# A change to a kernel

A Trainium2 kernel in raw Bass. Each change is traced through the code before it is run; then its result is given, and at the end why.

## The inputs

From the reference program:

~~~python
D_MODEL = 2048
BATCH = 1
SEQ = 256
DEPTH = 2
BRANCH_W = D_MODEL // 2
N_BRANCH = 4
CHUNK = 64
EPS = 1e-6
GDN_HEADS = 8
GDN_DK = BRANCH_W // GDN_HEADS
GDN_CONV = 4
GDN_QKV = 3 * BRANCH_W
HGRN_HEADS = 8
HGRN_DK = BRANCH_W // HGRN_HEADS
S5_GROUP = 16
S5_GROUPS = BRANCH_W // S5_GROUP
S5_STATE = 64
RET_HEADS = 8
RET_DK = BRANCH_W // RET_HEADS
ROPE_BASE = 10000.0
MAX_START = 4096
GATE_COLS = N_BRANCH * D_MODEL
SPLIT_SIZES = (GDN_QKV, GDN_HEADS, GDN_HEADS, BRANCH_W,
               BRANCH_W, BRANCH_W, BRANCH_W, BRANCH_W,
               BRANCH_W, BRANCH_W,
               BRANCH_W, BRANCH_W, BRANCH_W, BRANCH_W,
               GATE_COLS)
N_IN = sum(SPLIT_SIZES)
kernel_name = 'hybrid_gdn_hgrn2_s5_retention_gated_merge'
~~~

The reference program's inputs, by name, type and shape:

~~~text
x: float32 [1, 256, 2048]
positions: int32 [1, 256]
norm_w: float32 [2, 2048]
w_in: float32 [2, 2048, 22544]
gdn_conv_w: float32 [2, 3072, 4]
gdn_a_log: float32 [2, 8]
gdn_dt_bias: float32 [2, 8]
gdn_norm_w: float32 [2, 128]
hgrn_lb_logits: float32 [2, 1024]
hgrn_norm_w: float32 [2, 128]
s5_lambda_re: float32 [2, 64, 64]
s5_lambda_im: float32 [2, 64, 64]
s5_log_dt: float32 [2, 64]
s5_b_re: float32 [2, 64, 64, 16]
s5_b_im: float32 [2, 64, 64, 16]
s5_c_re: float32 [2, 64, 16, 64]
s5_c_im: float32 [2, 64, 16, 64]
s5_d: float32 [2, 1024]
s5_glu_w: float32 [2, 1024, 1024]
s5_glu_b: float32 [2, 1024]
w_branch: float32 [2, 4, 1024, 2048]
w_out: float32 [2, 2048, 2048]
final_norm_w: float32 [2048]
~~~

## The kernel

This version passes the check below. Parts that the changes do not touch are left out, as marked.

~~~python
import math
from contextlib import ExitStack
import numpy as np
import concourse.bass as bass
from concourse import mybir
P = 128
D_MODEL, SEQ, DEPTH = 2048, 256, 2
BRANCH_W = D_MODEL // 2
UNITS = BRANCH_W // P
KT = D_MODEL // P
KB = BRANCH_W // P
EPS = 1e-6
# ... lines 13 to 38 left out
DMA_LOW = (6, 7, 8, 9, 10, 16, 18, 20, 22)
# ... lines 40 to 49 left out
RAW_USES = UNITS * USES + POST_SLOTS // RING
SPLITS = RAW_USES * RING
# ... lines 52 to 64 left out
def lows_made(n, i):
    same = [j for j in DMA_LOW if j % 2 == i % 2]
    return n * len(same) + same.index(i) + 1
def highs_negated(n, i):
    return n * len(DMA_LOW) + DMA_LOW.index(i) + 1
# ... lines 70 to 101 left out
    ahead = (np.arange(SEQ)[None, :] - i[:, None])[:, None, :]
# ... lines 103 to 121 left out
def trunk_kernel(nc, A, out):
# ... lines 123 to 126 left out
    with ctx:
# ... lines 128 to 156 left out
        ident, upto, neg_upto, after, mask_dt, mask_ds = (sq[:, a, :] for a in range(6))
# ... lines 158 to 173 left out
        vec = sb("vec", [P, V_ROWS])
# ... lines 175 to 207 left out
        gk2, gq2 = (tt[:, 2 * n:2 * n + 2, :].rearrange("p a n -> p (a n)") for n in range(2))
# ... lines 209 to 269 left out
        squares_in, consts_in, pos_in, x_out = (
            sem("squares_in"), sem("consts_in"), sem("pos_in"), sem("x_out"))
# ... lines 272 to 283 left out
        vec_rowsT, vec_ready = sem("vec_rowsT"), sem("vec_ready")
        s5_rows_ready, s5_rowsT, s5_par_ready = sem("s5_rows_ready"), sem("s5_rowsT"), sem("s5_par_ready")
        x_scaled, x_half, x_summed, x_weighed, final_ready, final_act, final_w_in = (
            sem("x_scaled"), sem("x_half"), sem("x_summed"), sem("x_weighed"), sem("final_ready"), sem("final_act"),
            sem("final_w_in"))
# ... lines 289 to 330 left out
        def _(sp):
            for c in range(CHUNKS):
                sp.dma_start(x_tok[:, 1, c * WIDE:(c + 1) * WIDE], XV[:, 1, c * WIDE:(c + 1) * WIDE]).then_inc(x_in[c], 16)
            sp.dma_start(sq[:, :, :], A["c_squares"]).then_inc(squares_in, 16)
            for l in range(DEPTH):
# ... lines 336 to 347 left out
                for u in range(UNITS):
                    base = r0 + u * USES
                    for i in range(HALVES):
# ... lines 351 to 357 left out
                        if i - RING in DMA_LOW:
# ... lines 359 to 391 left out
            sp.wait_ge(x_out, 16 * CHUNKS)
        @block.gpsimd
        def _(pool):
            pool.sem_inc(pj_read, 2)
            pool.sem_inc(split_used, RING)
            for s in raw_used + [ga_r, gb_r, ha_r, ra_r, sa_r, gdn_qkv_used, hgrn_used, ret_used, s5_used,
                                 bc_used, params_used]:
                pool.sem_inc(s, 1)
            def add_raw(i, n):
                if lows_made(n, i) > 1:
                    pool.wait_ge(low_landed[i % 2], 16 * (lows_made(n, i) - 1))
                pool.wait_ge(high_negated, highs_negated(n, i))
                pool.dma_start(w_lo[i % RING][:, OWN:, :], raw_w[i % RING][:, OWN:, :], accum_op=ALU.add).then_inc(
                    low_landed[i % 2], 16)
            def s5_matrices(n):
                l, u = n // UNITS, n % UNITS
                n1 = n + 1
                pool.wait_ge(bc_used, n1)
                for a, name in enumerate(("s5_b_re", "s5_b_im")):
                    for j in range(ST):
                        pool.dma_start(b_raw[:, a, j, :], A[name][ds(l, 1), ds(u * (2 * ST) + 2 * j, 2), :, :]
                                       .rearrange("l g p c -> (l g p) c")).then_inc(bc_in, 16)
                for a, name in enumerate(("s5_c_re", "s5_c_im")):
# ... lines 415 to 420 stand in the diff
                for a, (b, m) in enumerate(((0, 0), (1, 1), (0, 1), (1, 0))):
                    nc.gpsimd.tensor_tensor(b_t[:, a], b_raw[:, b], scale[m], ALU.mult)
                cview = bc_pad[:, 2:4, :].rearrange("p n (g s) -> p n g s", g=2)
                for a in range(2):
                    nc.gpsimd.tensor_tensor(
                        cview[:, a], c_raw[:, a, :].unsqueeze(1).to_broadcast([P, 2, S5_STATE]),
                        cmask[:, a, :].rearrange("p (g s) -> p g s", g=2), ALU.mult)
                pool.drain()
                bview = bc_pad[:, 0:2, :].rearrange("p n (j g c) -> p n j g c", j=ST, g=2)
                for g in range(2):
                    rows_g = slice(64 * g, 64 * g + 64)
                    nc.gpsimd.tensor_tensor(bview[rows_g, 0, :, g, :], b_t[rows_g, 0], b_t[rows_g, 1],
                                            ALU.subtract)
                    nc.gpsimd.tensor_tensor(bview[rows_g, 1, :, g, :], b_t[rows_g, 2], b_t[rows_g, 3],
                                            ALU.add)
                pool.drain().then_inc(bc_padded, 1)
            for l in range(DEPTH):
                l1 = l + 1
                pool.wait_ge(params_used, l1)
                rows = [(V_NORM, A["norm_w"][ds(l, 1), :], 16), (V_LB0, A["hgrn_lb_logits"][0:1, :], 8),
                        (V_LB1, A["hgrn_lb_logits"][1:2, :], 8), (V_S5D, A["s5_d"][ds(l, 1), :], 8),
                        (V_GLUB, A["s5_glu_b"][ds(l, 1), :], 8), (V_GNW, A["gdn_norm_w"][ds(l, 1), :], 1),
                        (V_HNW, A["hgrn_norm_w"][ds(l, 1), :], 1)]
                for r, src, n in rows:
                    pool.dma_start(vec_rows[r:r + n, :], src.rearrange("l (t p) -> (l t) p", p=P)).then_inc(
                        vec_in, 16)
                if l == 0:
                    pool.wait_ge(ms_ready, 1)
                    nc.gpsimd.tensor_tensor(x_rs[:, :], x_rs[:, :], mhalf[:, 0:2], ALU.pow).then_inc(rms_ready, 1)
                    pool.wait_ge(diag_ready, 1)
                pool.dma_start(w_ab[:, :].rearrange("p (k n) -> p k n", k=KT),
                               W[ds(l, 1), :, :, GAB:GAB + 2 * UNITS].rearrange(
                                   "l p k n -> (l p) k n")).then_inc(ab_in, 16)
                pool.dma_start(conv_w[:, :, :], A["gdn_conv_w"][ds(l, 1), :, :].rearrange(
                    "l (t p) k -> (l p) t k", p=P)).then_inc(params_in, 16)
                pool.dma_start(a_log[:, :], A["gdn_a_log"][ds(l, 1), :].to_broadcast([P, UNITS])).then_inc(
                    params_in, 16)
                pool.dma_start(dt_bias[:, :], A["gdn_dt_bias"][ds(l, 1), :].to_broadcast([P, UNITS])).then_inc(
                    params_in, 16)
                if l:
                    pool.wait_ge(ms_ready, l1)
                    nc.gpsimd.tensor_tensor(x_rs[:, :], x_rs[:, :], mhalf[:, 0:2], ALU.pow).then_inc(rms_ready, 1)
                else:
                    pool.wait_ge(consts_in, 16 * 5)
                    s5_matrices(0)
                for u in range(UNITS):
# ... lines 467 to 473 stand in the diff
                        nc.gpsimd.tensor_tensor(r_rs[:, :], r_rs[:, :], mhalf[:, 0:2], ALU.pow).then_inc(r_rs_ready, 1)
                    pool.wait_ge(dec_raised, n1)
                    nc.gpsimd.tensor_tensor(dec_t[:, 0:3:2, :], dec_t[:, 0:3:2, :],
                                            upto.unsqueeze(1).to_broadcast([P, 2, P]), ALU.mult).then_inc(dec_masked, 1)
                    if u:
                        for i in DMA_LOW:
                            if i < 10:
                                add_raw(i, n1 - 1)
                    pool.wait_ge(gsum_ready, n1)
                    nc.gpsimd.tensor_tensor(gnorm[:, :], gnorm[:, :], mhalf[:, 0:4], ALU.pow).then_inc(
                        gnorm_ready, 1)
                    if 10 in DMA_LOW:
                        add_raw(10, n1 - 1)
                    pool.dma_start(ret_decay[:, :], A["c_ret"][:, ds(u, 1), :].rearrange(
                        "p a n -> p (a n)")).then_inc(ret_in, 16)
                    if n1 < DEPTH * UNITS:
                        s5_matrices(n1)
                    for i in DMA_LOW:
                        if i > 10:
                            add_raw(i, n1 - 1)
                    def inverse_root(ms):
                        nc.gpsimd.tensor_tensor(ms[:, 2:4], ms[:, 0:2], eps_p[:, :], ALU.add)
                        pool.drain()
# ... lines 497 to 512 left out
        def _(act):
# ... lines 514 to 518 left out
            act.dma_start(log_dt[:, :], A["s5_log_dt"].rearrange("l (j g) -> (l j) g", g=2)).then_inc(s5_in, 16)
            def square_x(c, a):
                return A_(gate_s[:, a, :], x_tok[:, a, c * WIDE:(c + 1) * WIDE], ACT.Square,
                          accum_out=x_sq[:, c, a:a + 1])
            for c in range(CHUNKS):
                act.wait_ge(x_in[c], 16 * 2)
                square_x(c, 0)
                act.drain()
            act.drain().then_inc(sq_ready, 2)
            act.wait_ge(s5_in, 16 * 3)
            A_(log_dt[:, :], log_dt[:, :], ACT.Exp).then_inc(s5_act, 1)
            def split_hi(i, s0, r0, joints, negate=False):
                act.wait_ge(split_used, s0 + (i + 1))
                act.wait_ge(raw_full[i % RING], 16 * (r0 + i // RING + 1) + 16 * (len(JOINT) - 1) * joints)
                if negate:
                    A_(w_lo[i % RING][:, OWN:, :], raw_w[i % RING][:, OWN:, :], ACT.Copy, scale=-1.0).then_inc(
                        high_negated, 1)
                A_(w_hi[i % RING][:, :, :], raw_w[i % RING][:, :, :], ACT.Copy).then_inc(hi_ready, 1)
            for l in range(DEPTH):
                l1 = l + 1
                sl, rl = l * SPLITS, l * RAW_USES
                if l == 0:
                    split_hi(0, sl, rl, 0)
                    act.wait_ge(s5_dve, 1)
                    A_(s5_rows[:, 0, :], lam_t[:, 0, :], ACT.Exp)
                    A_(lam_t[:, 2, :], lam_t[:, 0, :], ACT.Tanh, scale=0.5)
                for i in range(KT // 2):
                    if l == 0 and i == 4:
                        split_hi(1, sl, rl, 0)
                    act.wait_ge(x_scaled, l * (KT // 2) + i + 1)
                    for j in range(2):
                        k = 2 * i + j
                        last = A_(h_hi[:, k, :], x_banks[i % XBANKS][:, j * SEQ:(j + 1) * SEQ], ACT.Copy,
                                  scale=vec[:, V_NORM + k:V_NORM + k + 1])
                    last.then_inc(h_hi_ready, 1)
# ... lines 554 to 564 stand in the diff
                    act.drain()
                    A_(s5_im, s5_re, ACT.Copy, bias=MAGIC).then_inc(phase_rounded, 1)
                def sines(n):
                    act.wait_ge(phase_ready, n + 1)
                    A_(s5_sin, s5_re, ACT.Sin, scale=-SIN_TURN)
                    A_(s5_cos, s5_re, ACT.Sin, scale=SIN_TURN / 2)
                    act.drain()
                def cosines():
                    A_(s5_cos, s5_cos, ACT.Square, scale=math.sqrt(2.0))
                    act.drain()
                    A_(s5_cos, s5_cos, ACT.Copy, scale=-1.0, bias=1.0).then_inc(sincos_ready, 1)
                def gate_logits():
                    act.wait_ge(ab_projected, l1)
                    A_(abT, RA[0:2 * UNITS, 0:SEQ], ACT.Copy).then_inc(ab_staged, 1)
                def gate_exps():
                    act.wait_ge(dve_p, l1)
                    A_(lb_t[:, 0:2, :], lb_t[:, 0:2, :], ACT.Exp)
                    A_(gate_t[:, 0], ab[:, :, 0:UNITS], ACT.Exp, scale=-1.0)
                    A_(gate_t[:, 2], gate_t[:, 2], ACT.Exp, scale=-1.0)
                    act.wait_ge(params_in, 16 * PAR_DMAS * l1)
                    A_(a_log[:, :], a_log[:, :], ACT.Exp)
                    act.drain()
                    A_(gate_t[:, 2], gate_t[:, 2], ACT.Ln, bias=1.0).then_inc(act_p, 1)
# ... lines 588 to 601 left out
                for u in range(UNITS):
                    n = l * UNITS + u
                    n1 = n + 1
                    s0, r0 = sl + u * HALVES, rl + u * USES
# ... lines 606 to 610 left out
                    def ahead(i):
                        split_hi(i + RING, s0, r0, n * (JOINTS // RING) + joints_landed(i + RING), i + RING in DMA_LOW)
# ... lines 613 to 623 left out
                    def silu_conv(m, square=None):
                        act.wait_ge(conv_summed, cv0 + (m + 1))
                        t = (gk, gq, gv)[m]
                        last = A_(t, t, ACT.Silu)
                        if square is not None:
                            act.drain()
                            last = A_(square, t, ACT.Square)
                        last.then_inc(conv_done, 1)
# ... lines 632 to 646 left out
                        else:
                            act.wait_ge(split_used, s0 + (JOINT0 + JOINTS + RING))
                        A_(hrv[:, a, :, :], PJ[a][:, 0:2 * P].rearrange("p (t n) -> p t n", t=2), ACT.Copy)
                        A_(yT[:, 0:2, u, a * P:(a + 1) * P], PJ[a][:, 2 * P:4 * P].rearrange("p (t n) -> p t n", t=2),
                           ACT.Silu).then_inc(pj_read, 1)
                    def finish(branch, bank_, weight):
                        return A_(gate_of(branch), bank_[:, 0:SEQ], ACT.Copy, scale=vec[:, weight:weight + 1])
                    def stage_rope(m, b):
                        act.wait_ge(summed, parts_summed(n, b))
                        A_(rsw[m][0:64, :], rx[m][64:128, :], ACT.Copy)
                        A_(rsw[m][64:128, :], rx[m][0:64, :], ACT.Copy)
                        act.drain().then_inc(rope_staged, 1)
                    def stage_bc():
                        act.wait_ge(sa_w, sa0 + 1)
                        A_(bc_T[:, :, :], SA, ACT.Copy).then_inc(sa_r, 1)
                    ahead(0)
                    if u == 0:
                        ahead(1)
                        gate_logits()
                        if l:
                            stage_bc()
                        ahead(2)
                        gate_exps()
# ... lines 670 to 690 stand in the diff
                        ahead(1)
                        ahead(2)
                        decays()
                        stage_conv(B_GK, 0)
                        act.drain().then_inc(conv_staged, 1)
                        ahead(3)
                        ahead(4)
                        silu_conv(0)
                        stage_conv(B_GQ, 1)
                        act.drain().then_inc(conv_staged, 1)
                        ahead(5)
                        silu_conv(1, gq2)
                        ahead(6)
                    A_(hsig[:, 0, :], projected(B_HF), ACT.Tanh, scale=0.5).then_inc(pj_read, 1)
                    act.drain()
                    if u == 0:
                        act.wait_ge(bounds_ready, l1)
                    act.wait_ge(hgrn_used, n1)
                    A_(hf[:, :], hsig[:, 0, :], ACT.Identity, scale=lb[:, u, 0:1], bias=lb[:, u, 1:2])
                    A_(hk[:, :], hsig[:, 0, :], ACT.Identity, scale=lb[:, u, 2:3], bias=lb[:, u, 0:1])
                    act.drain().then_inc(hf_hk_ready, 1)
                    ahead(7)
                    if n == 0:
# ... lines 714 to 736 left out
                    silu_conv(2)
# ... lines 738 to 783 left out
                p0, pr = sl + POST_SPLIT0, rl + UNITS * USES
                q0 = l * STEPS
                def ahead(j):
                    split_hi(j + RING, p0, pr, l1 * UNITS * (JOINTS // RING))
# ... lines 788 to 880 left out
        def _(dve):
# ... lines 882 to 885 left out
            nc.vector.memset(h_att[:, :, :], 0.0)
            nc.vector.memset(bc_pad[:, :, :], 0.0)
            nc.vector.memset(ones[:, :], 1.0).then_inc(ones_set, 1)
            nc.vector.memset(s5_par[:, :, STATE_ROWS:], 0.0)
            nc.vector.memset(mhalf[:, :], -0.5)
            nc.vector.memset(eps_p[:, :], EPS * P)
            nc.vector.memset(w_abp[:, 2 * KT * 2 * UNITS:].bitcast(f32), 0.0)
            def reduce_turns(dst, angle, n_buf):
                TS(n_buf, angle, 1.0 / TWO_PI, MAGIC, ALU.mult, ALU.add)
                dve.drain()
                TS(n_buf, n_buf, MAGIC, None, ALU.subtract)
                dve.drain()
                for c in (C1, C2, C3):
                    STT(angle, n_buf, -c, angle, ALU.mult, ALU.add)
                    dve.drain()
                TS(dst, angle, 1.0 / TWO_PI, 0.5, ALU.mult, ALU.min)
                dve.drain()
                return TS(dst, dst, -0.5, None, ALU.max)
            L = lambda a: lam_t[:, a, :]
            def s5_angles():
                dve.wait_ge(s5_act, 1)
                dtb = log_dt[:, :].unsqueeze(2).to_broadcast([STATE_ROWS, 2, S5_STATE])
                v3 = lambda ap: ap.rearrange("p (g s) -> p g s", g=2)
# ... lines 909 to 914 stand in the diff
                xv = x_tok[:, a, c * WIDE:(c + 1) * WIDE]
                return STT(squares, xv, 1.0, xv, ALU.mult, ALU.mult, accum_out=x_sq[:, c, a:a + 1])
            def mean_part(n):
                dve.wait_ge(sq_ready, 2 * n - 1)
                TT(x_part[:, :], x_sq[:, 0, :], x_sq[:, 1, :], ALU.add)
                dve.drain()
                TT(x_part[:, :], x_part[:, :], x_sq[:, 2, :], ALU.add)
                dve.drain()
                TS(x_part[:, :], x_part[:, :], 1.0 / D_MODEL, EPS, ALU.mult, ALU.add)
                dve.drain()
            def mean_square(n):
                dve.wait_ge(sq_ready, 2 * n)
                STT(x_rs[:, :], x_sq[:, CHUNKS - 1, :], 1.0 / D_MODEL, x_part[:, :], ALU.mult, ALU.add).then_inc(
                    ms_ready, 1)
            def rope_angles():
                dve.wait_ge(pos_in, 16)
                dve.wait_ge(consts_in, 16 * 5)
                CP(rope_at, rms.bitcast(i32))
                dve.drain()
                TS(rope_at, rope_at, ccols[:, 0:1], None, ALU.mult)
                dve.drain()
                reduce_turns(rms, rope_at, rope_n).then_inc(rope_ready, 1)
            def rope_factors():
# ... lines 938 to 980 left out
                TT(L(9), L(8), lam[:, 1, :], ALU.mult)
                dve.drain()
                TT(L(5), L(5), L(6), ALU.add)
                TT(L(7), L(7), L(9), ALU.subtract)
                dve.drain()
                TT(s5_rows[:, 2, :], L(5), L(10), ALU.mult)
                TT(s5_rows[:, 3, :], L(7), L(10), ALU.mult)
                dve.drain().then_inc(s5_rows_ready, 1)
            def s5_params():
                dve.wait_ge(s5_rowsT, 1)
                CP(s5_par[:, :, 0:STATE_ROWS], GB[:, P:P + 4 * STATE_ROWS].rearrange("p (a n) -> p a n", a=4))
                dve.drain().then_inc(s5_par_ready, 1)
            def diagonal(n):
                dve.wait_ge(rms_ready, n)
                for a in range(2):
                    TS(am[:, a, :], ident, x_rs[:, a:a + 1], None, ALU.mult)
                dve.drain().then_inc(diag_ready, 1)
            def split_lo(i, s0, ks=HALF):
                dve.wait_ge(hi_ready, s0 + (i + 1))
                TT(w_lo[i % RING][:, 0:ks, :], raw_w[i % RING][:, 0:ks, :], w_hi[i % RING][:, 0:ks, :].bitcast(f32),
                   ALU.subtract).then_inc(raw_used[i % RING], 1)
            for l in range(DEPTH):
                l1 = l + 1
# ... lines 1004 to 1013 stand in the diff
                    split_lo(RING - 1, sl)
                def s5_phases(n):
                    dve.wait_ge(phase_rounded, n + 1)
                    STT(s5_re, s5_im, MAGIC, s5_re, ALU.subtract, ALU.subtract).then_inc(phase_ready, 1)
                for i in range(KT // 2):
                    dve.wait_ge(h_hi_ready, l * (KT // 2) + i + 1)
                    for j in range(2):
                        k = 2 * i + j
                        last = STT(h_lo[:, k, :], x_banks[i % XBANKS][:, j * SEQ:(j + 1) * SEQ],
                                   vec[:, V_NORM + k:V_NORM + k + 1], h_hi[:, k, :].bitcast(f32), ALU.mult, ALU.subtract)
                    last.then_inc(h_ready, 1)
                    if l == 0 and i in (3, 6):
                        split_lo(i // 6, sl)
                dve.wait_ge(ab_hi, l1)
# ... lines 1028 to 1033 stand in the diff
                def gate_sums():
                    V0, V1 = vec[:, V_LB0:V_LB0 + UNITS], vec[:, V_LB1:V_LB1 + UNITS]
                    TT(lb_t[:, 2, :], V0, V1, ALU.max)
                    dve.wait_ge(ab_written, l1)
                    CP(ab[:, :, :], RA[:, SEQ:SEQ + 4 * UNITS].rearrange("p (a n) -> p a n", a=2))
                    dve.drain()
                    TT(lb_t[:, 0, :], V0, lb_t[:, 2, :], ALU.subtract)
                    TT(lb_t[:, 1, :], V1, lb_t[:, 2, :], ALU.subtract)
                    dve.wait_ge(params_in, 16 * PAR_DMAS * l1)
                    TT(gate_t[:, 1], ab[:, :, UNITS:2 * UNITS],
                       dt_bias[:, :].unsqueeze(1).to_broadcast([P, 2, UNITS]), ALU.add)
                    dve.drain()
                    TS(gate_t[:, 3], gate_t[:, 1], 0.0, None, ALU.max)
                    STT(gate_t[:, 2], gate_t[:, 1], -1.0, gate_t[:, 1], ALU.mult, ALU.max)
                    dve.drain().then_inc(dve_p, 1)
                def gate_steps():
                    dve.wait_ge(act_p, l1)
                    TS(gate_t[:, 0], gate_t[:, 0], 1.0, None, ALU.add)
                    TT(gate_t[:, 3], gate_t[:, 3], gate_t[:, 2], ALU.add)
                    dve.drain()
                    beta_out = unit_cols[:, :, C_BETA0:C_BETA1 + 1].rearrange("p u a -> p a u")
                    nc.vector.reciprocal(beta_out, gate_t[:, 0])
                    STT(gate_g[:, :, :], gate_t[:, 3], -1.0, a_log[:, :].unsqueeze(1).to_broadcast([P, 2, UNITS]),
                        ALU.mult, ALU.mult).then_inc(g_ready, 1)
                def bounds():
                    if l == 0:
                        dve.wait_ge(consts_in, 16 * 5)
                    TT(lb_t[:, 2, :], lb_t[:, 0, :], lb_t[:, 1, :], ALU.add)
                    dve.drain()
                    nc.vector.reciprocal(lb_t[:, 2, :], lb_t[:, 2, :])
                    dve.drain()
                    TT(lb_t[:, 0, :], lb_t[:, 0, :], lb_t[:, 2, :], ALU.mult)
                    TT(lb_t[:, 1, :], lb_t[:, 1, :], lb_t[:, 2, :], ALU.mult)
                    dve.drain()
                    STT(lb_t[:, 1, :], lb_t[:, 1, :], lsel[:, ds(l, 1)], lb_t[:, 0, :], ALU.mult, ALU.add)
                    dve.drain()
                    TT(lb_t[:, 2, :], lb_t[:, 1, :], lb_t[:, 0, :], ALU.subtract)
                    dve.drain()
                    TS(lb[:, :, 0], lb_t[:, 2, :], -0.5, 0.5, ALU.mult, ALU.add)
                    TS(lb[:, :, 1], lb_t[:, 2, :], 0.5, 0.5, ALU.mult, ALU.add)
                    TS(lb[:, :, 2], lb_t[:, 2, :], 0.5, -0.5, ALU.mult, ALU.add)
                    dve.drain().then_inc(bounds_ready, 1)
# ... lines 1076 to 1103 left out
                for u in range(UNITS):
# ... lines 1105 to 1129 left out
                    s0 = sl + u * HALVES
                    def ahead(i):
                        split_lo(i + RING, s0, OWN if i + RING in DMA_LOW else HALF)
# ... lines 1133 to 1157 left out
                    def s5_add(half):
                        j = slice(2 * half, 2 * half + 2)
                        TT(s5_re[:, j], s5_p[:, 0:2], s5_q[:, 0:2], ALU.add)
                        TT(s5_im[:, j], s5_p[:, 2:4], s5_q[:, 2:4], ALU.subtract)
                        dve.drain()
# ... lines 1163 to 1212 left out
                            TS(dec_t[:, 2 * a, :], row, at, 0.0, ALU.subtract, ALU.min)
                            TS(dec_s[:, a, :], row, at, 0.0, ALU.subtract, ALU.max)
                        TS(dec_t[:, 1, :], GB[:, P:2 * P], unit_cols[:, u, C_SUF0:C_SUF0 + 1], None, ALU.add).then_inc(
                            gb_r, 1)
                        dve.drain().then_inc(dec_logs, 1)
                    if u == 0:
                        ahead(0)
                        if n == 0:
                            s5_ratio()
                        sum_parts(B_SU)
                        ahead(1)
                        gate_sums()
                        if n:
                            dve.wait_ge(sincos_ready, n1)
                            s5_turn(0)
                        gate_steps()
                        if n:
                            s5_add(0)
                        else:
                            s5_params()
                        ahead(2)
                        gate_columns()
                        conv_taps(0)
# ... lines 1236 to 1252 stand in the diff
                        ahead(1)
                        ret_variance(u - 1)
                        decay_logs()
                        ret_normalize(u - 1)
                        dve.wait_ge(sincos_ready, n1)
                        s5_turn(0)
                        ahead(2)
                        s5_add(0)
                        conv_taps(0)
                        ahead(3)
                        s5_turn(1)
                        conv_taps(1)
                        ahead(4)
                        ahead(5)
                        s5_add(1)
                    dve.wait_ge(ga_w, ga0 + 1)
                    for a in range(2):
                        STT(vt[:, :], GA[:, a * P:(a + 1) * P], 1.0, ident, ALU.mult, ALU.mult,
                            accum_out=gnorm[:, a:a + 1])
                        dve.drain()
                    TS(gnorm[:, 0:2], gnorm[:, 0:2], EPS, None, ALU.add)
                    dve.wait_ge(gb_w, gb0 + 2)
                    TS(gnorm[:, 2:4], GB[:, 0:2], EPS, None, ALU.add).then_inc(gb_r, 1)
# ... lines 1276 to 1281 stand in the diff
                    dve.drain()
                    TT(gfac[:, 2:4], gfac[:, 0:2], gnorm[:, 0:2], ALU.mult)
                    dve.drain()
                    TS(gfac[:, 4:6], gfac[:, 2:4], -1.0, None, ALU.mult)
                    dve.wait_ge(ga_w, ga0 + 1)
                    dve.wait_ge(dec_s_ready, n1)
                    for a in range(2):
                        STT(am[:, a, :], GA[:, a * P:(a + 1) * P], gfac[:, 2 + a:3 + a], dec_s[:, a, :],
                            ALU.mult, ALU.mult)
# ... lines 1291 to 1296 stand in the diff
                    TT(g_att[:, :, :].rearrange("p a n -> p (a n)"), GA[:, 0:3 * P],
                       dec_t[:, :, :].rearrange("p a n -> p (a n)"), ALU.mult)
                    dve.drain().then_inc(ga_r, 1)
                    ahead(8)
                    TT(tt[:, 0:4:2, :], ident.unsqueeze(1).to_broadcast([P, 2, P]), xm[0][:, :, :], ALU.subtract)
                    dve.wait_ge(ga_w, ga0 + 3)
                    CP(am[:, 1, :], GA[:, 2 * P:3 * P])
                    STT(tt[:, 1:4:2, :], GA[:, 0:2 * P].rearrange("p (a n) -> p a n", a=2), -1.0,
                        ident.unsqueeze(1).to_broadcast([P, 2, P]), ALU.mult, ALU.add)
                    dve.drain()
                    level_mask(1)
                    dve.drain().then_inc(ga_r, 1)
                    if u:
                        s5_scan(0)
                        ahead(9)
                        s5_scan(1)
                        invert(1)
                        dve.wait_ge(hq_staged, n1)
                        h_scores(0)
                        ahead(10)
                        h_scores(1)
                        ahead(11)
                        invert(2)
                        h_scores(2)
                        ahead(12)
                        h_scores(3)
                        ahead(13)
                    else:
                        if n == 0:
                            dve.wait_ge(sincos_ready, n1)
                            s5_turn(0)
# ... lines 1328 to 1333 stand in the diff
                        dve.wait_ge(hq_staged, n1)
                        h_scores(0)
                        if n == 0:
                            s5_turn(1)
                        else:
                            s5_scan(0)
                        ahead(11)
                        if n == 0:
                            s5_add(1)
                            rope_factors()
                        h_scores(1)
                        ahead(12)
                        invert(2)
                        h_scores(2)
                        if n == 0:
                            s5_scan(0)
                        ahead(13)
                        h_scores(3)
                        s5_scan(1)
                    invert(3)
                    h_scores(4)
                    ahead(14)
                    ahead(15)
# ... lines 1357 to 1398 left out
                    if u + 1 < UNITS:
                        s5_phases(n + 1)
# ... lines 1401 to 1424 left out
                p0, q0 = sl + POST_SPLIT0, l * STEPS
                def ahead(j):
                    split_lo(j + RING, p0)
# ... lines 1428 to 1496 left out
                for c in range(CHUNKS):
                    for j in range(OUT_SLOT0 + c * GATE_SLOTS, OUT_SLOT0 + (c + 1) * GATE_SLOTS):
# ... lines 1499 to 1503 left out
                        if l1 < DEPTH and c == 1 and j == OUT_SLOT0 + GATE_SLOTS + 5:
                            s5_phases(l1 * UNITS)
# ... lines 1506 to 1520 left out
            last.then_inc(final_ready, 1)
            n = slice((CHUNKS - 1) * WIDE, CHUNKS * WIDE)
            for a in range(2):
                last = STT(x_tok[:, a, n], x_tok[:, a, n], x_rs[:, a:a + 1], final_w[:, n], ALU.mult, ALU.mult)
            last.then_inc(final_ready, 1)
        @block.tensor
        def _(pe):
            def MM(o, w, m, start=True, stop=True):
                return nc.tensor.matmul(o, w, m, start=start, stop=stop)
            TR = nc.tensor.transpose
            def keep_awake(products):
                for _ in range(products):
                    MM(RA[:, 0:P], ones[:, :], ones[:, :])
            pe.wait_ge(ones_set, 1)
            pe.wait_ge(x_in[CHUNKS - 1], 16 * 2)
            keep_awake(5)
            pe.wait_ge(squares_in, 16)
            def three_pass(o, w, k, h, first, last):
                (wh, wl), (mh, ml) = w(k), h(k)
                MM(o, wh, mh, first, False)
                MM(o, wh, ml, False, False)
                return MM(o, wl, mh, False, last)
            for l in range(DEPTH):
                l1 = l + 1
# ... lines 1545 to 1552 stand in the diff
                    if i >= XBANKS:
                        pe.wait_ge(h_ready, x0 + (i - XBANKS + 1))
                    for j in range(2):
                        for a in range(2):
                            last = MM(x_banks[i % XBANKS][:, j * SEQ + a * P:j * SEQ + (a + 1) * P],
                                      x_tok[:, a, (2 * i + j) * P:(2 * i + j + 1) * P], am[:, a, :])
                    last.then_inc(x_scaled, 1)
                for i in range(KT // 2):
                    scale_x(i)
                AB = 2 * UNITS
                def s5_rows_turn():
                    pe.wait_ge(s5_rows_ready, 1)
                    for a in range(4):
                        last = MM(GB[:, P + a * STATE_ROWS:P + (a + 1) * STATE_ROWS], s5_rows[:, a, :],
                                  ident[0:STATE_ROWS, 0:STATE_ROWS])
                    last.then_inc(s5_rowsT, 1)
                def ab_project():
                    pe.wait_ge(ab_split, l1)
                    for k in range(KT):
                        last = three_pass(
                            RA[:, 0:SEQ],
                            lambda k: (w_abp[:, k * AB:k * AB + P], w_abp[:, (KT + k) * AB:(KT + k) * AB + P]), k,
                            lambda k: (h_hi[:, k, :], h_lo[:, k, :]), k == 0, k == KT - 1)
                    last.then_inc(ab_projected, 1)
# ... lines 1577 to 1585 left out
                for u in range(UNITS):
# ... lines 1587 to 1590 left out
                    r0 = rl + u * USES
                    def project(i):
# ... lines 1593 to 1601 left out
                        for k in range(HALF):
                            if i in DMA_LOW and k == OWN:
# ... lines 1604 to 1614 left out
                                              h == 0 and k == 0, h == 1 and k == HALF - 1)
                        last.then_inc(split_used, 1)
                    def project_joint(i):
                        pe.wait_ge(raw_used[i % RING], r0 + (i // RING + 2))
                        w = [t[i % RING][:, :, :].rearrange("p k n -> p (k n)") for t in (w_hi, w_lo)]
                        order = [(a, j) for a in range(2) for j in range(2)]
                        if i in DMA_LOW:
                            order = [(a, j) for j in range(2) for a in range(2)]
                        for a, j in order:
                            if i == JOINT0 and j == 0:
                                pe.wait_ge(pj_read, pj0 + (JOINT0 // 2 + a + 1))
                            if i in DMA_LOW and (a, j) == (0, 1):
                                pe.wait_ge(low_landed[i % 2], 16 * lows_made(n, i))
                            k = 2 * (i - JOINT0) + j
                            wh, wl = (t[:, j * WIDE:(j + 1) * WIDE] for t in w)
                            mh, ml = (t[:, k, a * P:(a + 1) * P] for t in (h_hi, h_lo))
                            MM(PJ[a][:, :], mh, wh, k == 0, False)
                            MM(PJ[a][:, :], mh, wl, False, False)
                            last = MM(PJ[a][:, :], ml, wh, False, k == KT - 1)
                            if a == 0 and k == KT - 1:
                                last.then_inc(joint_half, 1)
                        last.then_inc(split_used, 1)
                    def gdn_bank(stage):
# ... lines 1638 to 1643 stand in the diff
                        last.then_inc(gb_w, 1)
                    def g_norms():
                        pe.wait_ge(conv_done, cv0 + 2)
                        pe.wait_ge(gb_r, gb0 + 2)
                        for a in range(2):
                            last = MM(GB[:, a:a + 1], gq2[:, a * P:(a + 1) * P], ones[:, 0:1])
                        last.then_inc(gb_w, 1)
                    def g_gram_k():
                        pe.wait_ge(conv_done, cv0 + 1)
                        gdn_bank(0)
                        if n:
                            pe.wait_ge(sa_r, sa0 + 4)
                        for a in range(2):
                            MM(GA[:, a * P:(a + 1) * P], gk[:, a * P:(a + 1) * P], gk[:, a * P:(a + 1) * P])
                        MM(GA[:, 2 * P:3 * P], gk[:, 0:P], gk[:, P:2 * P]).then_inc(ga_w, 1)
                    def g_values():
                        pe.wait_ge(conv_done, cv0 + 3)
                        pe.wait_ge(gb_r, gb0 + 3)
                        for a in range(2):
                            last = TR(GB[:, a * P:(a + 1) * P], gv[:, a * P:(a + 1) * P], ident)
                        last.then_inc(gb_w, 1)
                    def g_gram_q():
                        gdn_bank(1)
# ... lines 1667 to 1875 left out
                p0, pr, q0 = sl + POST_SPLIT0, rl + UNITS * USES, l * STEPS
# ... lines 1877 to 1985 left out
~~~

## The check

Each version is built for the chip and then run in the instruction-level simulator with its race detector on. The run must end, and the outputs must be finite and agree with the reference within bounds. A version can fail by a data race, a semaphore race, a deadlock, NaN or inf, wrong values, a read of memory that it has not written, or a refusal by the build. The simulator fills memory that was never written with NaN and refuses most reads of bytes that still belong to an earlier tile.

## Change 1, to the kernel above

~~~diff
--- before.py
+++ after.py
@@ -415,6 +415,8 @@
                     pool.dma_start(c_raw[:, a, :], A[name][ds(l, 1), ds(u * (2 * ST), 2 * ST), :, :].rearrange(
                         "l g c p -> (l g c) p")).then_inc(bc_in, 16)
                 pool.wait_ge(bc_in, n1 * (16 * (2 * ST + 2)))
+                if n == 0:
+                    add_raw(DMA_LOW[0], 0)
                 pool.wait_ge(s5_par_ready, 1)
                 scale = [s5_par[:, 2 + a, ds(n * ST, ST)].unsqueeze(2).to_broadcast([P, ST, S5_GROUP])
                          for a in range(2)]
@@ -467,7 +469,7 @@
                     n1 = l * UNITS + u + 1
                     if u == 0:
                         for i in DMA_LOW:
-                            if i < 10:
+                            if i < 10 and (l or i > DMA_LOW[0]):
                                 add_raw(i, n1 - 1)
                     else:
                         pool.wait_ge(r_var_ready, n1 - 1)
@@ -554,11 +556,11 @@
                 act.wait_ge(ab_in, 16 * l1)
                 A_(w_abp[:, 0:KT * 2 * UNITS], w_ab[:, :], ACT.Copy).then_inc(ab_hi, 1)
                 if l == 0:
+                    split_hi(2, sl, rl, 0)
+                    split_hi(3, sl, rl, 0)
                     act.wait_ge(s5_dve, 2)
                     A_(lam_t[:, 3, :], s5_rows[:, 1, :], ACT.Sin, scale=SIN_TURN)
                     A_(lam_t[:, 4, :], s5_rows[:, 1, :], ACT.Sin, scale=SIN_TURN / 2).then_inc(s5_act, 1)
-                    split_hi(2, sl, rl, 0)
-                    split_hi(3, sl, rl, 0)
                 def phases(n):
                     for j in range(ST):
                         A_(s5_re[:, j, :], steps[:, :], ACT.Copy, scale=s5_par[:, 1, n * ST + j:n * ST + j + 1])
@@ -670,21 +672,20 @@
                         stage_conv(B_GK, 0)
                         act.drain().then_inc(conv_staged, 1)
                         ahead(3)
-                        silu_conv(0)
                         act.wait_ge(g_ready, l1)
                         spread_gates(0)
+                        silu_conv(0)
                         ahead(4)
                         stage_conv(B_GQ, 1)
                         act.drain().then_inc(conv_staged, 1)
                         ahead(5)
+                        silu_conv(1, gq2)
                         decays()
                         if n == 0:
                             stage_bc()
-                        ahead(6)
-                        silu_conv(1, gq2)
-                        if n == 0:
                             act.wait_ge(s5_par_ready, 1)
                             phases(0)
+                        ahead(6)
                     else:
                         stage_bc()
                         delta_finish(u - 1)
@@ -909,6 +910,7 @@
                 TT(v3(L(0)), v3(lam[:, 0, :]), dtb, ALU.mult)
                 TT(v3(L(1)), v3(lam[:, 1, :]), dtb, ALU.mult)
                 dve.drain().then_inc(s5_dve, 1)
+            def s5_turns():
                 reduce_turns(s5_rows[:, 1, :], L(1), L(5))
                 dve.drain().then_inc(s5_dve, 1)
             def square_x(c, a, squares):
@@ -1004,10 +1006,10 @@
                 a0 = l * 2
                 sl = l * SPLITS
                 mean_square(l1)
+                dve.wait_ge(squares_in, 16)
+                diagonal(l1)
                 dve.wait_ge(vec_rowsT, l1)
                 CP(vec[:, :], GB[:, 0:V_ROWS]).then_inc(vec_ready, 1)
-                dve.wait_ge(squares_in, 16)
-                diagonal(l1)
                 if l == 0:
                     s5_angles()
                 else:
@@ -1028,6 +1030,7 @@
                 TT(w_abp[:, KT * 2 * UNITS:2 * KT * 2 * UNITS], w_ab[:, :], w_abp[:, 0:KT * 2 * UNITS].bitcast(f32),
                    ALU.subtract).then_inc(ab_split, 1)
                 if l == 0:
+                    s5_turns()
                     split_lo(2, sl)
                     split_lo(3, sl)
                     s5_growth()
@@ -1236,17 +1239,14 @@
                         ahead(3)
                         if n:
                             s5_turn(1)
+                        else:
+                            rope_angles()
                         ahead(4)
                         conv_taps(1)
                         ahead(5)
-                        if n:
-                            s5_add(1)
                         decay_logs()
-                        bounds()
-                        ahead(6)
                         if n == 0:
-                            rope_angles()
-                            s5_phases(0)
+                            bounds()
                     else:
                         ahead(0)
                         sum_parts(B_SU)
@@ -1276,6 +1276,8 @@
                     dve.drain().then_inc(gsum_ready, 1)
                     if u:
                         ahead(6)
+                    elif n:
+                        bounds()
                     dve.wait_ge(gnorm_ready, n1)
                     TT(gfac[:, 0:2], gnorm[:, 0:2], unit_cols[:, u, C_BETA0:C_BETA1 + 1], ALU.mult)
                     TS(gfac[:, 6:8], gnorm[:, 2:4], DK_SCALE, None, ALU.mult)
@@ -1291,6 +1293,10 @@
                     TT(kx[:, :], GA[:, 2 * P:3 * P], dec_t[:, 1, :], ALU.mult).then_inc(ga_r, 1)
                     dve.drain()
                     TT(xm[0][:, :, :], am[:, :, :], lower[:, 0, :].unsqueeze(1).to_broadcast([P, 2, P]), ALU.mult)
+                    if u == 0:
+                        ahead(6)
+                        if n == 0:
+                            s5_phases(0)
                     ahead(7)
                     dve.wait_ge(ga_w, ga0 + 2)
                     dve.wait_ge(dec_masked, n1)
@@ -1328,6 +1334,7 @@
                             ahead(9)
                             s5_add(0)
                         else:
+                            s5_add(1)
                             ahead(9)
                         ahead(10)
                         invert(1)
@@ -1545,8 +1552,6 @@
                 sl, rl = l * SPLITS, l * RAW_USES
                 pe.wait_ge(vec_in, 16 * VEC_DMAS * l1)
                 MM(GB[:, 0:V_ROWS], vec_rows[:, :], ident[0:V_ROWS, 0:V_ROWS]).then_inc(vec_rowsT, 1)
-                if l == 0:
-                    keep_awake(3)
                 pe.wait_ge(diag_ready, l1)
                 x0 = l * (KT // 2)
                 def scale_x(i):
@@ -1638,6 +1643,8 @@
                         pe.wait_ge(ga_r, ga0 + (stage + 1))
                     def g_rows():
                         pe.wait_ge(spread_ready, n1)
+                        if n == 0:
+                            pe.wait_ge(s5_par_ready, 1)
                         pe.wait_ge(gb_r, gb0 + 1)
                         for a in range(2):
                             last = MM(GB[:, a * P:(a + 1) * P], g_wide[:, a, :], upto)
~~~

### Trace

1. Hunks in order.
- Pool `s5_matrices`: for n == 0, `add_raw(DMA_LOW[0], 0)` goes ahead of the `s5_par_ready` wait. It touches w_lo, raw_w, low_landed and high_negated.
- Pool unit loop: half 6 is skipped when l == 0 and u == 0.
- ACT: `split_hi(2)` and `split_hi(3)` go ahead of the `s5_dve` 2 wait.
- ACT unit 0: spread_gates comes before silu_conv(0). silu_conv(1) comes before decays. `ahead(6)` goes last.
- DVE: `s5_angles` is cut in two, with a new `s5_turns`.
- DVE layer head: `diagonal(l1)` now comes before `CP(vec...)`. It touches am, diag_ready, GB, vec, vec_rowsT and vec_ready.
- DVE: `s5_turns()` is called after ab_split.
- DVE unit 0: rope_angles comes earlier. bounds stays for n == 0 and moves past gsum_ready for layer 1. ahead(6), s5_phases(0) and s5_add(1) come later.
- PE: keep_awake(3) is removed. g_rows gains a wait on s5_par_ready.

2. Does the early add_raw(6, 0) block Pool for ever? It needs `high_negated` >= highs_negated(0, 6) = 1. Layer 0 splits halves 0 to 3 up front and `ahead(i)` takes i + RING, so the ring is 4 and half 6 is ACT's `ahead(2)`. ACT issues that before gate_exps. DVE's s5_params comes after gate_steps, which waits act_p from gate_exps. The negation therefore already precedes s5_par_ready, the next thing Pool waits for, and no new cycle arises.

3. Is the half-6 add made exactly once, with the right count? In layer 0 unit 0 the filter `l or i > DMA_LOW[0]` leaves 7, 8 and 9. lows_made(0, 6) = 1, so there is no low_landed wait. lows_made(0, 8) = 2 waits low_landed[0] >= 16, which half 6 supplies. Layer 1 has l true and takes 6 to 9. Units above 0 use the other branch and take 6 as well. The counts hold.

4. s5_dve: the first increment now ends s5_angles and the second ends s5_turns. ACT waits 1 before reading `lam_t[:, 0, :]` and 2 before reading `s5_rows[:, 1, :]`. DVE reaches s5_turns after `ab_hi`, which ACT gives before its splits. DVE's split_lo(2) wants hi_ready 3, which ACT gives without needing s5_dve 2. Increment order on hi_ready stays 0, 1, 2, 3. s5_growth still follows s5_turns on DVE. No cycle here.

5. The layer head on DVE. Before the change the order was:
`CP(vec[:, :], GB[:, 0:V_ROWS]).then_inc(vec_ready, 1)`, then `diagonal(l1)`, which ends in `dve.drain().then_inc(diag_ready, 1)`. A consumer behind diag_ready thus came after the copy into vec. After the change, diag_ready is raised first, then DVE waits vec_rowsT, then it writes vec.
First question: deadlock? PE issues the vec_rows matmul before waiting diag_ready, and diagonal waits only rms_ready from Pool. No cycle.

6. Second question: who reads vec, and behind what? ACT's layer loop is printed without a gap from `for l in range(DEPTH)` to `last.then_inc(h_hi_ready, 1)`. It waits `act.wait_ge(x_scaled, l * (KT // 2) + i + 1)` and then executes an ACTIVATE with `scale=vec[:, V_NORM + k:V_NORM + k + 1]`. No wait on vec_ready stands there. x_scaled comes from PE's scale_x, which waits diag_ready and, only for i >= XBANKS, h_ready.

7. Layer 0 by hand, i = 0. ACT has executed `act.wait_ge(s5_dve, 1)` beforehand. DVE raises that in s5_angles after a drain, and s5_angles follows CP(vec). So layer 0 remains ordered by s5_dve.

8. Layer 1 by hand, i = 0. The block under `if l == 0` is skipped, so no s5_dve wait exists.
- DVE: mean_square(2), wait squares_in, diagonal(2), diag_ready = 2, wait vec_rowsT 2, CP(vec).
- PE: vec_rows matmul with vec_rowsT = 2, wait diag_ready 2, scale_x(0), x_scaled = KT // 2 + 1 = 9.
- ACT: wait x_scaled 9, read vec[:, 0:1] and vec[:, 1:2] as scales for h_hi.
The chain to ACT leaves DVE at diag_ready, before CP. The vec_rowsT increment only lets DVE begin the copy, and says nothing of its end. Nothing printed orders the layer-1 write of vec against this read. The old chain went through the drain in diagonal, and that is what is lost.

9. Could a later trip close it? For i >= XBANKS, PE waits h_ready, which DVE raises after CP, so those reads are ordered. For i below XBANKS, the first banks have no such wait. ACT's lines 788 to 880, the tail of layer 0, are left out. A wait on vec_ready 2 there would close it, but the printed code had no need of one. DVE's own reads of vec follow CP on its queue and wait h_hi_ready, so they do not help ACT. The Trainium skill's big-picture page says that engines run in parallel and synchronize only through semaphores, so the likely small time gap gives no order.

10. Is diagonal's own write to am still ordered against PE's last reads of am in layer 0, with the vec_rowsT wait now behind it? mean_square(2) waits sq_ready 4, which follows the updated x of layer 0, and that needs later PE products. The exact waits are in omitted lines and are left open. For layer 0 nobody reads am before scale_x.

11. g_rows: it writes GB columns 0 to 255, while s5_params reads GB from column P up. The new `pe.wait_ge(s5_par_ready, 1)` orders the write behind that read. DVE raises it after gate_steps and without needing g_rows, so it cannot hang.

12. ACT unit 0: spread_gates waits g_ready, which DVE gives in gate_steps before conv_taps(0), so placing it ahead of silu_conv(0) costs no cycle. silu_conv(1) needs conv_taps(1), which DVE issues before decay_logs, matching ACT's decays after it. phases(0) needs s5_par_ready, already given. `ahead(6)` on DVE waits for ACT's, which depends on nothing after DVE's position in the printed lines.

13. bounds: in layer 1 it sits after gsum_ready, and ACT waits bounds_ready only after its ahead(6). Pool's gnorm pow does not need it. In layer 0, consts_in is waited inside. For layer 1, s5_add(1) now precedes ahead(9) and s5_scan(0). Whether invert or another helper reuses s5_p in between is in omitted lines.

14. Weighing. Semaphore counts and the moved splits hold where printed. The fault met first is the layer-1 read of vec by ACT, unordered with DVE's copy on every schedule, because the copy moved behind diag_ready and only layer 0 has the s5_dve wait. The race detector should report it even if the timing happens to deliver the new weights. The forecast is a data race on vec. The remaining doubt is an unseen vec_ready wait in ACT's layer-0 tail.

Verdict before the run: it fails with a data race (chance of passing: 13 in 100).

### Result

The version failed with a data race.

~~~text
RaceCondition: Single-core race (core 0)
READ(vec) without proper synchronization with prior op WRITE(vec) which is DVE instruction #1726, but this READ is only synchronized with DVE instructions through #1725.
Prior Instruction I-12017 : DVE TensorCopy wait:S[vec_rowsT]>=2 out=[dt.float32@vec_set:[[50, 128], [1, 50]]] in=[dt.float32@GB_set:[[512, 128], [1, 50]]]  update:S[vec_ready]++1
Current Instruction I-6206 : ACT Activation wait:S[x_scaled]>=9 out=[dt.float32r@h_parts_set:[[8192, 128], [1, 256]]] in=[dt.float32@S4_set+1536:[[2048, 128], [1, 256]], 0, dt.float32@vec_set:[[50, 128], [1, 1]], 0] func=ActivationFunctionType.Copy 
~~~

## Trying a fix

Steps 6 and 8 found this: DVE's layer-1 `CP(vec...)` is I-12017, #1726, and ACT's I-6206 waits only x_scaled>=9, which covers DVE through #1725. A repair must make ACT wait for `vec_ready`; placed before the scale loop, that wait keeps `diagonal` first.

~~~diff
--- before.py
+++ after.py
@@ -545,4 +545,5 @@
                     A_(s5_rows[:, 0, :], lam_t[:, 0, :], ACT.Exp)
                     A_(lam_t[:, 2, :], lam_t[:, 0, :], ACT.Tanh, scale=0.5)
+                act.wait_ge(vec_ready, l1)
                 for i in range(KT // 2):
                     if l == 0 and i == 4:
~~~

The copy raises `vec_ready` once per layer on completion, so waiting for l1 orders every scale read after it, in both layers. No cycle arises: the copy needs only `diagonal` and PE's vec_rows product, and PE issues that before waiting `diag_ready`. The remaining risks are a left-out extra increment of `vec_ready` and later layer-1 faults the race hid, mainly around the moved `s5_add(1)` and `bounds()`. Passing is the likelier outcome. Chance of passing: 85 in 100.

The patched version passed the check.

The run confirms that the one added wait removes the reported race and that neither a cycle nor a further fault appears; the patched version was not run on a chip. The patch cures the fault. The try's "must" is too strict: a wait for `vec_ready` on PE before it raises `x_scaled`, or the copy put back before `diagonal`, would order the read as well. `act.wait_ge(vec_ready, l1)` gives up only the unsafe overlap of copy and scale reads, and keeps `diagonal` first. In layer 0 it repeats an order that `s5_dve` already gives. No other printed place needs the same repair.

## Why change 1 failed

The deciding rule is that a read on another engine needs a semaphore chain from the write's completion. It rests on the Trainium skill's architecture page. Before the change, `dve.drain().then_inc(diag_ready, 1)` followed the copy, so the chain through PE's `scale_x` carried that order to ACT.

A chip has the same unordered pair, and ACT could scale with layer 0's weights. The architecture page calls such access a real hazard. Whether timing would expose it was not run.

The trace in hindsight. The forecast was right. Steps 6 and 8 decided it, and step 7 rightly cleared layer 0.

Step 9 says that DVE's own reads of `vec` follow the copy on its queue and wait for `h_hi_ready`, but it did not ask whether they had relied on the drain in `diagonal`. In the patched version they need none: ACT waits for `vec_ready` before it raises `h_hi_ready`, so the chain through ACT orders DVE's reads in the `h_lo` loop after the copy's completion.

Steps 9, 10, 13 and 14 left doubts on omitted lines. The message settles that of 9 and 14: no unseen wait orders the layer-1 read. The patched version keeps the placement of `diagonal`, `s5_add(1)` and the moved splits, so the doubts of steps 10 and 13 ended in no reported fault.

To carry over. When a write moves past the drain and increment that used to follow it, list every reader on other engines and on its own that relied on that increment or drain, and trace each layer separately, since a wait under `if l == 0` can cover only the first.
